# A change to a kernel

A Trainium2 kernel in raw Bass. Each change is traced through the code before it is run; then its result is given, and at the end why.

## The inputs

From the reference program:

~~~python
D_MODEL = 1024
BATCH = 1
SEQ = 512
DEPTH = 1
DEC_BATCH = 8
DEC_SEQ = 4
PAST_LEN = 2048
PAGE_SIZE = 128
N_HEADS = 8
HEAD_DIM = 64
D_ATTN = N_HEADS * HEAD_DIM
MOBA_BLOCK = 256
MOBA_TOPK = 3
Q_BLOCK = 128
N_GROUPS = 8
D_SGU = 512
GROUP_DIM = D_SGU // N_GROUPS
CHUNK = 128
N_BUCKETS = 32
MAX_DISTANCE = 128
EPS = 1e-6
LN_EPS = 1e-5
SPLIT_POINTS = (D_ATTN, 2 * D_ATTN, 3 * D_ATTN, 4 * D_ATTN, 4 * D_ATTN + D_SGU, 4 * D_ATTN + 2 * D_SGU, 4 * D_ATTN + 3 * D_SGU, 4 * D_ATTN + 3 * D_SGU + D_MODEL)
D_IN_PROJ = 4 * D_ATTN + 3 * D_SGU + 2 * D_MODEL
kernel_name = 'hybrid_moba_gmlp_decode_step'
_drawn_inputs = setup_inputs
def setup_inputs(seed: int = 0) -> dict:
    key = jax.random.key(seed)
    ks = jax.random.split(key, 18)
    n_pages = PAST_LEN // PAGE_SIZE
    n_used = DEC_BATCH * n_pages
    n_phys = (5 * n_used) // 4
    nrm = jax.random.normal
    f32 = jnp.float32
    x_prompt = nrm(ks[0], (BATCH, SEQ, D_MODEL), f32)
    x_sample = nrm(ks[1], (DEC_BATCH, DEC_SEQ, D_MODEL), f32)
    cache_k = nrm(ks[2], (DEPTH, n_phys, PAGE_SIZE, N_HEADS, HEAD_DIM), f32)
    cache_v = nrm(ks[3], (DEPTH, n_phys, PAGE_SIZE, N_HEADS, HEAD_DIM), f32)
    page_table = jax.random.permutation(ks[4], n_phys)[:n_used].reshape(DEC_BATCH, n_pages).astype(jnp.int32)
    rel_bias = 0.5 * nrm(ks[5], (N_BUCKETS, N_HEADS), f32)
    norm_g = 1.0 + 0.1 * nrm(ks[6], (DEPTH, D_MODEL), f32)
    w_in = nrm(ks[7], (DEPTH, D_MODEL, D_IN_PROJ), f32) * D_MODEL ** -0.5
    sgu_ln_g = 1.0 + 0.1 * nrm(ks[8], (DEPTH, D_SGU), f32)
    sgu_ln_b = 0.02 * nrm(ks[9], (DEPTH, D_SGU), f32)
    w_s = nrm(ks[10], (DEPTH, N_GROUPS, CHUNK, CHUNK), f32) * CHUNK ** -0.5
    b_s = 1.0 + 0.1 * nrm(ks[11], (DEPTH, N_GROUPS, CHUNK), f32)
    w_pa = nrm(ks[12], (DEPTH, D_ATTN, D_MODEL), f32) * D_ATTN ** -0.5
    w_pb = nrm(ks[13], (DEPTH, D_SGU, D_MODEL), f32) * D_SGU ** -0.5
    w_o = nrm(ks[14], (DEPTH, D_MODEL, D_MODEL), f32) * D_MODEL ** -0.5
    final_norm_g = 1.0 + 0.1 * nrm(ks[15], (D_MODEL,), f32)
    return {'x_prompt': x_prompt, 'x_sample': x_sample, 'cache_k': cache_k, 'cache_v': cache_v,
            'page_table': page_table, 'rel_bias': rel_bias, 'norm_g': norm_g, 'w_in': w_in,
            'sgu_ln_g': sgu_ln_g, 'sgu_ln_b': sgu_ln_b, 'w_s': w_s, 'b_s': b_s,
            'w_pa': w_pa, 'w_pb': w_pb, 'w_o': w_o, 'final_norm_g': final_norm_g}
def setup_inputs(seed=0):
    import zlib
    import numpy as np
    out = dict(_drawn_inputs(seed))
    spreads = {}
    factors = {'cache_k': 3.185, 'cache_v': 2.94, 'sgu_ln_b': 2.893, 'b_s': 2.74}
    for name, (base, spread) in spreads.items():
        noise = np.random.default_rng([zlib.crc32(name.encode()), seed]).standard_normal(out[name].shape)
        drawn = base * np.exp(spread * noise) if base else spread * noise
        out[name] = jnp.asarray(drawn.astype(out[name].dtype))
    for name, factor in factors.items():
        out[name] = (out[name] * factor).astype(out[name].dtype)
    return out
~~~

## The kernel

This version passes the check below. Parts that the changes do not touch are left out, as marked.

~~~python
import math
from contextlib import ExitStack
import numpy as np
import concourse.bass as bass
from concourse import mybir
F32 = mybir.dt.float32
F32R = mybir.dt.float32r
I32 = mybir.dt.int32
ALU = mybir.AluOpType
ACT = mybir.ActivationFunctionType
AX = mybir.AxisListType
P = 128
DM = 1024
SEQ = 512
NB = 8
TD = 4
NSR = NB * TD
ROWS = SEQ + NSR
HALF = ROWS // 2
KC = DM // P
NH = 8
HD = 64
DA = NH * HD
PAIRS = DA // P
# ... lines 25 to 27 left out
PAGES = NB * NPG
TOPK = 3
NBUCK = 32
# ... lines 31 to 36 left out
GELU_S = math.sqrt(0.044715)
VLEN = 384
KR = 5
# ... lines 40 to 45 stand in the diff
N_TILES = 60
GA, GB, GMA, GU, GV, GMB = 0, 4, 8, 16, 20, 16
PIECES = [(2 * i, 2 * i + 1) for i in range(6)] + [(12,), (13,), (14,), (15,)]
# ... lines 49 to 53 left out
def bucket(d):
# ... lines 55 to 57 left out
    half = NBUCK // 2
# ... lines 59 to 65 left out
C_ID, C_SUM, C_OWN, C_PAIR, C_TRI = 0, 128, 256, 260, 262
C_COLS = 326
# ... lines 68 to 95 left out
def matmuls_before(n):
    if n <= T_PB:
        return 2 * n
    return 2 * T_PB + 4 * min(n - T_PB, 8) + 2 * max(n - T_WO, 0)
# ... lines 100 to 110 left out
def build(nc, x_p, x_s, cache_k, cache_v, page_table, rel_bias, norm_g, w_in, ln_g, ln_b, w_s, b_s, w_pa, w_pb,
          w_o, fin_g, cst, ini, sgc, y_p, y_s, k_p, v_p, k_s, v_s, sgu_s):
    with ExitStack() as ctx:
        top = [(nc.sbuf_base + 31) // 32 * 32]
        def at(name, shape, dt, offset):
            return nc.alloc_sbuf_tensor_at(name, shape, dt, offset=offset)
        def sb(name, shape, dt=F32):
            size = 4 * int(np.prod(shape[1:]))
            off = top[0]
            top[0] += (size + 31) // 32 * 32
            return at(name, shape, dt, off)
        def sem(name):
            return ctx.enter_context(nc.semaphore(name))
# ... lines 124 to 131 stand in the diff
        KT = sb("KT", [P, KB, PAIRS, P])
        v_at = top[0]
        VRAW = sb("VRAW", [P, VR_, DA])
        qk_at = top[0]
        QT = sb("QT", [P, PAIRS, ROWS])
        KTS = sb("KTS", [P, PAIRS, ROWS])
        VROW = sb("VROW", [P, 4, DA])
        TPH = sb("TPH", [P, NH, 2 * P])
        APX = sb("APX", [P, 2, SEQ])
        APT = sb("APT", [P, 2, SEQ])
        g_at = top[0]
        G = sb("G", [P, 24, ROWS])
        TG = sb("TG", [P, 2, ROWS])
        CST = sb("CST", [P, C_COLS])
        PTB = sb("PTB", [1, PAGES], I32)
        QC = sb("QC", [P, NB, PAIRS, 32])
        LOCS = sb("LOCS", [32, NB, 32])
        B15 = at("B15", [P, P], F32, top[0] - 4 * NB * 32)[96:128, :]
        VS = sb("VS", [P, DA])
# ... lines 151 to 172 left out
        LMX0 = sb("LMX0", [P, NB])
        LMX = sb("LMX", [P, NB])
# ... lines 175 to 180 left out
        assert top[0] <= nc.sbuf_usable_end, (top[0], nc.sbuf_usable_end)
        o = g_at
        XR = at("XR", [P, 5, DM], F32, o); o += 5 * DM * 4
        GBC = at("GBC", [P, DM], F32, o); o += DM * 4
        JUNK = at("JUNK", [P, DM], F32, o); o += DM * 4
        INI = at("INI", [NBUCK, I_COLS], F32, o); o += I_COLS * 4
        TAB = at("TAB", [NBUCK, NH], F32, o); o += NH * 4
        TB = at("TB", [NBUCK, TD, P], F32, o); o += TD * P * 4
# ... lines 189 to 198 stand in the diff
        mh_at = o
        VEX = at("VEX", [P, 8, DA], F32, o)
        VN = at("VN", [P, 4, DA], F32, o); o += 4 * DA * 4
        VNS = at("VNS", [NSR, DA], F32, o); o += DA * 4
        WSR = at("WSR", [P, NH, P], F32, o); o += NH * P * 4
        TZ = at("TZ", [P, 2, PAIRS, P], F32, o - NH * P * 4)
        WST = at("WST", [P, NH, P], F32, o); o += NH * P * 4
        WSB = at("WSB", [NSR, NH, NSR], F32, o); o += NH * NSR * 4
        LNG = at("LNG", [P, DA], F32, mh_at - PAIRS * ROWS * 4)
        LNB = at("LNB", [P, DA], F32, mh_at - PAIRS * ROWS * 4 + DA * 4)
        BSB = at("BSB", [P, PAIRS, P], F32, o)
        SGC = at("SGC", [P, T_COLS], F32, o); o += PAIRS * P * 4
        BST = at("BST", [P, 2, 8], F32, o); o += 64
        assert o <= g_at, (o, g_at)
        MH = at("MH", [P, KC, ROWS], F32R, mh_at)
        ML = at("ML", [P, KC, ROWS], F32R, kv_at)
        assert kv_at + 4 * KC * ROWS <= v_at
        FX = [at(f"FX{r}", [P, DM], F32, (x_at + 8704 + 4096 * r) if r < 2 else (x_at + 17408 + 8704 + 4096 * (r - 2)) if r < 4 else v_at)
              for r in range(5)]
        FG = at("FG", [P, DM], F32, v_at + 4096)
        FJ = at("FJ", [P, DM], F32, g_at + GB * ROWS * 4)
        FT = 16
        BK = [ctx.enter_context(nc.psum_tensor(f"BK{i}", [P, 512], F32)) for i in range(8)]
        SCB, OUT = BK[4], BK[5]
# ... lines 223 to 228 stand in the diff
        vec_d = nc.dram_tensor("vec_scratch", [NH, VLEN], F32, kind="Internal").ap()
        x_ld = [sem(f"x_ld{r}") for r in range(5)]
        id_ld, cst_ld, ini_ld, pt_ld, g_ld, w0_ld = (sem(n) for n in ("id_ld", "cst_ld", "ini_ld", "pt_ld", "g_ld", "w0_ld"))
        gbc_pe, gbc_ok = sem("gbc_pe"), sem("gbc_ok")
        w_ld = [sem("w_ld0"), sem("w_ld1")]
        k_ld = [sem(f"k_ld{i}") for i in range(KR)]
        v_ld = [sem(f"v_ld{i}") for i in range(VR_ + 8)]
        zero_ok, ss_ok, ms_ok, rstd_ok, xn_ok = sem("zero_ok"), sem("ss_ok"), sem("ms_ok"), sem("rstd_ok"), sem("xn_ok")
        xt_pe, xt_hi, xt_lo = sem("xt_pe"), sem("xt_hi"), sem("xt_lo")
        tb_ok, tab_pe, tab_ok, vec_st, tph_ld = sem("tb_ok"), sem("tab_pe"), sem("tab_ok"), sem("vec_st"), sem("tph_ld")
        w_hi, w_lo, pj = sem("w_hi"), sem("w_lo"), sem("pj")
# ... lines 240 to 245 stand in the diff
        pt_pe, pt_ev, lm_pe, lm_ev = sem("pt_pe"), sem("pt_ev"), sem("lm_pe"), sem("lm_ev")
        pv_pe, lv_pe, ots_ok, ot_pe, ot_ev = sem("pv_pe"), sem("lv_pe"), sem("ots_ok"), sem("ot_pe"), sem("ot_ev")
        ps_pe, pm_ok, ae_ok, ap_ok, at_pe = sem("ps_pe"), sem("pm_ok"), sem("ae_ok"), sem("ap_ok"), sem("at_pe")
        a0_ok, a1_ok, av_pe, av_ev = sem("a0_ok"), sem("a1_ok"), sem("av_pe"), sem("av_ev")
        tg_ok, ge_act, ge_dve, ug_ok = sem("tg_ok"), sem("ge_act"), sem("ge_dve"), sem("ug_ok")
        sgw_ld, ln_ld, bs_ld = sem("sgw_ld"), sem("ln_ld"), sem("bs_ld")
        wst_pe, wst_ok, wsb_pe, wsb_ok = sem("wst_pe"), sem("wst_ok"), sem("wsb_pe"), sem("wsb_ok")
        vr_pe, vr_ev, var_ok, vrs_ok, vn_ok, sgu_st = (sem(n) for n in ("vr_pe", "vr_ev", "var_ok", "vrs_ok", "vn_ok", "sgu_st"))
        z_pe, z_ev, yb_ok, ybh_ok, ybl_ok = sem("z_pe"), sem("z_ev"), sem("yb_ok"), sem("ybh_ok"), sem("ybl_ok")
        ya_ok, yah_ok, yal_ok = sem("ya_ok"), sem("yah_ok"), sem("yal_ok")
        mix_ok, mx_hi, mx_lo = sem("mix_ok"), sem("mx_hi"), sem("mx_lo")
        fx_ld, fg_ld, fr_pe, h_ok, fsa_ok, fma_ok, fss_ok, fms_ok, frs_ok, fy_ok, y_st = (sem(n) for n in (
            "fx_ld", "fg_ld", "fr_pe", "h_ok", "fsa_ok", "fma_ok", "fss_ok", "fms_ok", "frs_ok", "fy_ok", "y_st"))
        dchain = sem("dchain")
# ... lines 260 to 272 left out
        def _(sp):
            def load_w(m):
                wait(sp, w_lo, 2 * m - 2)
                slot = m % 2
                if 2 * m >= T_WO:
                    c = (m - T_WO // 2) * 2 * P
                    sp.dma_start(WRAW[:, slot], w_o[0, :, c:c + 2 * P].rearrange("(k p) n -> p k n", p=P)).then_inc(w_ld[slot], 16)
                elif 2 * m >= T_PB:
                    src = w_pb if 2 * m < T_PA else w_pa
                    for x in range(2):
# ... lines 283 to 289 stand in the diff
                sp.dma_start(XR[:, r, :], x_p[0, r * P:(r + 1) * P, :]).then_inc(x_ld[r], 16)
            sp.dma_start(GROW[:], norm_g).then_inc(g_ld, 16)
            load_x(0)
            sp.dma_start(CST[:, 0:P], cst[:, 0:P]).then_inc(id_ld, 16)
# ... lines 294 to 296 left out
            sp.dma_start(WRAW[:, 0, :, 0:P], w_in[0, :, c:c + P].rearrange("(k p) n -> p k n", p=P)).then_inc(w0_ld, 16)
            load_x(3)
            sp.dma_start(XR[0:NSR, 4, :], x_s.rearrange("b t d -> (b t) d")).then_inc(x_ld[4], 16)
            sp.dma_start(WRAW[:, 0, :, P:2 * P], w_in[0, :, c + P:c + 2 * P].rearrange("(k p) n -> p k n", p=P)).then_inc(w_ld[0], 16)
# ... lines 301 to 303 left out
            sp.dma_start(CST[:, P:], cst[:, P:]).then_inc(cst_ld, 16)
# ... lines 305 to 313 left out
            def load_v(i):
# ... lines 315 to 320 left out
                dst = VRAW[:, place, :] if place < VR_ else VEX[:, place - VR_, :]
                sp.dma_start(dst, cache_v[0, bass.ds(page, 1)].rearrange("a p h d -> (a p) (h d)")).then_inc(v_ld[place], 16)
# ... lines 323 to 331 left out
            for t in range(STEPS):
# ... lines 333 to 348 left out
                if t == 134:
                    sp.wait_ge(pj, matmuls_before(T_PB))
                    for r in range(4):
                        sp.dma_start(FX[r][:], x_p[0, r * P:(r + 1) * P, :]).then_inc(fx_ld, 16)
                if t == 83:
# ... lines 354 to 356 left out
                    sp.dma_start(LNG[:], bass.AP(ln_g.tensor, ln_g.offset, [[0, P], [1, DA]])).then_inc(ln_ld, 16)
                    sp.dma_start(LNB[:], bass.AP(ln_b.tensor, ln_b.offset, [[0, P], [1, DA]])).then_inc(ln_ld, 16)
                if t == 92:
                    sp.wait_ge(wsb_ok, 1)
                    for e in range(2):
                        sp.dma_start(BSB[e * HD:(e + 1) * HD], bass.AP(b_s.tensor, b_s.offset + e * P, [[0, HD], [2 * P, PAIRS], [1, P]])).then_inc(bs_ld, 16)
            for m in range(26, N_TILES // 2):
                load_w(m)
                if m == 26:
                    sp.wait_ge(pv_pe, PAGES)
                    sp.dma_start(FX[4][0:NSR, :], x_s.rearrange("b t d -> (b t) d")).then_inc(fx_ld, 16)
                    sp.dma_start(FG[:], bass.AP(fin_g.tensor, fin_g.offset, [[0, P], [1, DM]])).then_inc(fg_ld, 16)
            for r in range(5):
                sp.wait_ge(fy_ok, r + 1)
                if r < 4:
                    sp.dma_start(y_p[0, r * P:(r + 1) * P, :], FX[r][:]).then_inc(y_st, 16)
                else:
# ... lines 374 to 380 stand in the diff
            def half(n, h, XA=XH, XB=XL):
                if h == 0:
                    pe.wait_ge(w_lo, n + 1)
                wait(pe, pj_ev[h], evictions_before(n))
                cols = slice(h * HALF, (h + 1) * HALF)
                for i in range(KC):
                    k = MIXED[i] if n >= T_WO else i
                    if n == T_WO and i == 0:
                        pe.wait_ge(mx_lo, 6)
                    if n == T_WO and i == 6:
                        pe.wait_ge(mx_lo, 8 + 2 * h)
                    for w, x in ((WH, XA), (WH, XB), (WL, XA)):
                        last = mm(BK[h][:, 0:HALF], w[:, n % 2, k, :], x[:, k, cols], start=(i == 0 and w is WH and x is XA),
                                  stop=(i == KC - 1 and w is WL))
                    if i == KC - 1:
                        last.then_inc(pj, 1)
                    yield
            def branch(n, x, h, u, XA, XB):
                if u % 4 == 0:
                    pe.wait_ge(w_lo, n + 1)
                if u < 2:
                    pe.wait_ge(pj_ev[u], T_PB)
# ... lines 403 to 407 left out
                cols = slice(h * HALF, (h + 1) * HALF)
                for k in range(4):
# ... lines 410 to 412 left out
                    if k == 3:
                        last.then_inc(pj, 1)
                    yield
            def run(g, steps=99):
                for _ in range(steps):
                    if next(g, 0) == 0:
                        break
# ... lines 420 to 430 left out
            def turn_x(u):
                r, kk = u // 2, u % 2
                n = P if r < 4 else NSR
                wait(pe, xn_ok, r + 1)
                if u >= 6:
                    pe.wait_ge(xt_lo, u - 5)
                for j in range(4):
                    k = 4 * kk + j
                    last = pe.transpose(TX[u][:, j * n:(j + 1) * n], XR[0:n, r, k * P:(k + 1) * P], IDN[0:n, 0:n])
                last.then_inc(xt_pe, 1)
            def rows(n):
                i = n - 4
                pe.wait_ge(pj_ev[0], n + 1)
# ... lines 444 to 450 stand in the diff
            def early(n, h):
                pe.wait_ge(w_hi, n + 1)
                cols = slice(h * HALF, (h + 1) * HALF)
                for w, x in ((WH, XH), (WL, XH), (WH, XL)):
                    if w is WL:
                        pe.wait_ge(w_lo, n + 1)
                    if x is XL and n == 0:
                        pe.wait_ge(xt_lo, 10 if h else 6)
                    for k in range(KC):
                        if w is WH and x is XH and n == 0 and k % 4 == 0:
                            pe.wait_ge(xt_hi, (9 if h else 5) + k // 4)
                        last = mm(EARLY[n][h][:, 0:HALF], w[:, n % 2, k, :], x[:, k, cols], start=(k == 0 and w is WH and x is XH),
                                  stop=(k == KC - 1 and x is XL))
                        if k == KC - 1 and x is XL:
                            last.then_inc(pj, 1)
# ... lines 466 to 470 left out
            run(early(0, 0))
            first = early(1, 0)
            run(first, 16)
            turn_x(6)
            turn_x(7)
            run(first)
            turn_x(8)
# ... lines 478 to 484 stand in the diff
                    pe.wait_ge(tb_ok, 1)
                    for t in range(TD):
                        mm(BK[2][:, 0:P], TB[:, t, :], INI[:, I_E15 + t * P:I_E15 + (t + 1) * P], start=(t == 0), stop=(t == 3))
                    for t in range(TD):
                        mm(BK[3][0:32, 0:32], TB[:, t, 0:32], INI[:, I_ELOC + t * 32:I_ELOC + (t + 1) * 32], start=(t == 0), stop=(t == 3))
# ... lines 490 to 510 stand in the diff
                        pe.wait_ge(gm_ev, i // 16)
                    if i >= 20 and i % 16 == 4:
                        pe.wait_ge(pt_ev, i // 16)
# ... lines 514 to 519 left out
                for c in range(PAIRS):
# ... lines 521 to 640 left out
            def filling():
# ... lines 642 to 650 left out
                for u in range(16):
                    n, x, h = unit_of(u)
                    if u < 2:
                        pe.wait_ge(yal_ok, PAIRS + u)
                    yield from branch(n, x, h, 16 + u, XH, XL)
            fill = filling()
            for t in range(STEPS):
                if t % 16 == 1 and t > 16 and t < 144:
                    gate_sums(t // 16 - 1, t)
                if t < PAGES:
# ... lines 661 to 667 stand in the diff
                    if t == values_step(q):
                        for v in range(4 * q, 4 * q + 4):
                            page_values(v)
# ... lines 671 to 676 left out
                if t == 139:
                    turn_out(NB - 1, t)
# ... lines 679 to 694 left out
            def out_rows(u):
                kk, r = u // 5, u % 5
# ... lines 697 to 703 left out
            for n in range(T_WO, N_TILES):
                run(half(n, 0, MH, ML))
                second = half(n, 1, MH, ML)
                if n == T_WO + 4:
                    pe.wait_ge(pj_ev[0], evictions_before(n))
                    pe.wait_ge(pj_ev[1], evictions_before(n))
                    for u in range(5):
                        out_rows(u)
                if n == N_TILES - 1:
                    run(second, 4)
                    pe.wait_ge(pj_ev[0], evictions_before(N_TILES))
                    out_rows(5)
                    out_rows(6)
                run(second)
            pe.wait_ge(pj_ev[1], evictions_before(N_TILES))
# ... lines 719 to 721 left out
        def _(act):
            def copy(o, i):
                return act.activation(o, i, ACT.Copy)
            def split_hi(n):
                m = n // 2
                if n == 0:
                    act.wait_ge(w0_ld, 16)
# ... lines 729 to 734 stand in the diff
                act.wait_ge(x_ld[r], 16)
                wait(act, ss_ok, r)
                act.activation(JUNK[0:n], XR[0:n, r, :], ACT.Square, accum_out=SS[0:n, r:r + 1]).then_inc(ss_ok, 1)
            def x_hi(r):
                n = P if r < 4 else NSR
                for kk in range(2):
                    u = 2 * r + kk
                    act.wait_ge(xt_pe, u + 1)
                    copy(XH[:, 4 * kk:4 * kk + 4, r * P:r * P + n], TX[u][:, 0:4 * n].rearrange("p (k n) -> p k n", k=4)).then_inc(xt_hi, 1)
            squares(0)
            act.wait_ge(gbc_pe, 1)
            copy(GBC[:, 512:DM], BK[3][:]).then_inc(gbc_ok, 1)
# ... lines 747 to 749 left out
            split_hi(0)
            x_hi(1)
            x_hi(2)
            split_hi(1)
            squares(3)
            squares(4)
            x_hi(3)
            x_hi(4)
            for h in range(2):
                for n in range(2):
                    act.wait_ge(pj, 2 * h + n + 1)
# ... lines 761 to 777 stand in the diff
                copy(KT[:, i % KB], BK[2][:].rearrange("p (c n) -> p c n", c=PAIRS)).then_inc(kt_act, 1)
            def evict(n, h):
                act.wait_ge(pj, 2 * n + h + 1)
                cols = slice(h * HALF, (h + 1) * HALF)
                src = BK[h][:, 0:HALF]
                if T_GA <= n < T_GMA or T_GB <= n < T_GMB:
                    if T_GB <= n < T_GB + 2 and h == 0:
                        act.wait_ge(ge_dve, 14 + 2 * (n - T_GB))
# ... lines 786 to 793 stand in the diff
                elif n < T_GB:
                    copy(G[:, GU + n - T_GU, cols], src).then_inc(pj_ev[h], 1)
                else:
# ... lines 797 to 801 left out
                    act.activation(G[:, GMB + j, cols], src, ACT.Tanh, scale=0.5).then_inc(pj_ev[h], 1)
            def gelu_square(g):
                n = T_GV + g
                src = G[:, (GV if g < 4 else GU) + g % 4]
                act.wait_ge(pj_ev[0], n + 1)
                act.wait_ge(pj_ev[1], n + 1)
                wait(act, ge_dve, 2 * g - 2)
                act.activation(TG[:, g % 2], src, ACT.Square, scale=GELU_S).then_inc(ge_act, 1)
# ... lines 810 to 812 left out
            def exponentials(b):
# ... lines 814 to 819 left out
                act.activation(SCL[:], LOCS[:, b, :], ACT.Exp, bias=NEGM[0:32, :], scale=1.0 / UNIT, accum_out=L2[0:32, 4:5]).then_inc(ex_ok, 1)
            def probs_out(b):
                act.wait_ge(pt_pe, b + 1)
                copy(PT[:], BK[2][:].rearrange("p (x n) -> p x n", x=4)).then_inc(pt_ev, 1)
# ... lines 824 to 830 left out
            def prompt_out(i):
# ... lines 832 to 834 left out
                copy(APT[:, 0, 0:n], BK[6][:, 0:n]).then_inc(a0_ok, 1)
            def mix_high(m):
                n, x, h = unit_of(PIECES[m][0])
                j = mix_column(mix_tile(n), x)
                cols = slice(h * HALF, (h + len(PIECES[m])) * HALF)
# ... lines 840 to 843 left out
            for t in range(STEPS):
# ... lines 845 to 866 left out
                if t == 111:
                    act.wait_ge(yb_ok, 5)
                    copy(YBH[:], G[:, GB:GB + 4, :]).then_inc(ybh_ok, 1)
                if 133 <= t < 133 + PAIRS:
                    c = t - 133
                    act.wait_ge(av_ev, 16)
                    act.wait_ge(pj, matmuls_before(T_PB))
                    copy(XH[:, c, 0:SEQ], G[:, GA + c, 0:SEQ]).then_inc(yah_ok, 1)
                if t == 141:
                    act.wait_ge(ya_ok, 1)
                    copy(XH[:, 0:4, SEQ:ROWS], G[:, GA:GA + 4, SEQ:ROWS]).then_inc(yah_ok, 1)
# ... lines 878 to 884 left out
            def squares_of(r, kk, done):
                n = P if r < 4 else NSR
                act.wait_ge(h_ok, 5 * kk + r + 1)
                wait(act, done, r)
                half = slice(512 * kk, 512 * kk + 512)
                act.activation(FJ[0:n, half], FX[r][0:n, half], ACT.Square, accum_out=SS[0:n, 8 * kk + r:8 * kk + r + 1]).then_inc(done, 1)
            for n in range(T_WO, N_TILES):
                if n + 1 < N_TILES:
                    split_hi(n + 1)
                for h in range(2):
                    if n == N_TILES - 1 and h == 1:
                        squares_of(0, 1, fss_ok)
                    act.wait_ge(pj, matmuls_before(n) + h + 1)
                    copy(G[:, FT + n - T_WO, h * HALF:(h + 1) * HALF], BK[h][:, 0:HALF]).then_inc(pj_ev[h], 1)
# ... lines 899 to 903 left out
        def _(dve):
            chain = [0]
            def link(ins):
                ins.then_inc(dchain, 1)
                chain[0] += 1
                dve.wait_ge(dchain, chain[0])
            def f32(t):
# ... lines 911 to 916 stand in the diff
            dve.memset(NHALF[:], -0.5).then_inc(zero_ok, 1)
            dve.memset(TB[:], 0.0).then_inc(zero_ok, 1)
            dve.memset(QC[:], 0.0).then_inc(zero_ok, 1)
            dve.memset(PLT[:], 0.0).then_inc(zero_ok, 1)
            dve.memset(L2[:], 0.0).then_inc(zero_ok, 1)
            dve.memset(LMX0[:], 0.0).then_inc(zero_ok, 1)
# ... lines 923 to 925 left out
            def mean_square(r):
                n = P if r < 4 else NSR
                dve.wait_ge(ss_ok, r + 1)
                dve.tensor_scalar(MS[0:n, r:r + 1], SS[0:n, r:r + 1], 1.0 / DM, EPS, ALU.mult, ALU.add).then_inc(ms_ok, 1)
# ... lines 930 to 936 left out
            def x_lo(r):
                n = P if r < 4 else NSR
                for kk in range(2):
                    u = 2 * r + kk
                    dve.wait_ge(xt_hi, u + 1)
                    dst = slice(r * P, r * P + n)
                    dve.tensor_tensor(XL[:, 4 * kk:4 * kk + 4, dst], TX[u][:, 0:4 * n].rearrange("p (k n) -> p k n", k=4),
                                      f32(XH[:, 4 * kk:4 * kk + 4, dst]), ALU.subtract).then_inc(xt_lo, 1)
# ... lines 945 to 950 left out
            dve.wait_ge(w_lo, 1)
            split_lo(1)
            for r in range(3, 5):
                mean_square(r)
# ... lines 955 to 960 stand in the diff
                last = dve.tensor_copy(TB[:, t, t:t + 125:4].rearrange("p (g h) -> p g h", g=4),
                                       bass.AP(tab.tensor, tab.offset, [list(tab.ap[0]), [0, 4], [1, NH]]))
            last.then_inc(tb_ok, 1)
            def rows_out(n):
# ... lines 965 to 977 stand in the diff
                    for e in range(2):
# ... lines 979 to 994 stand in the diff
                    dve.tensor_copy(B15, BK[2][96:128, 0:P])
                    src = BK[3][0:32, 0:32]
                    dve.tensor_tensor(LOCS[:], bass.AP(src.tensor, src.offset, [list(src.ap[0]), [0, NB], [1, 32]]),
                                      INI[:, I_LOCM:I_LOCM + 256].rearrange("p (b n) -> p b n", b=NB), ALU.add)
                    dve.tensor_tensor(VEC[:], BK[3][0:NH, 64:64 + VLEN], INI[0:NH, I_VMASK:I_VMASK + VLEN], ALU.add).then_inc(tab_ok, 1)
            def page_out(i):
                dve.wait_ge(kt_pe, i + 1)
                wait(dve, sc_pe, (i - KB) // 4 + 1)
                dve.tensor_copy(KT[:, i % KB], BK[3][:].rearrange("p (c n) -> p c n", c=PAIRS)).then_inc(kt_dve, 1)
# ... lines 1004 to 1010 stand in the diff
                dve.scalar_tensor_tensor(out=G[:, g, cols], in0=TG[:, n % 2, cols], scalar=1.0, in1=BK[h][:, 0:HALF], op0=ALU.add,
                                         op1=ALU.mult).then_inc(pj_ev[h], 1)
            def gelu_inner(g):
                src = G[:, (GV if g < 4 else GU) + g % 4]
                dve.wait_ge(ge_act, 2 * g + 1)
                dve.scalar_tensor_tensor(out=TG[:, g % 2], in0=TG[:, g % 2], scalar=1.0, in1=src, op0=ALU.add, op1=ALU.mult).then_inc(ge_dve, 1)
            def gelu_outer(g):
                src = G[:, (GV if g < 4 else GU) + g % 4]
                dve.wait_ge(ge_act, 2 * g + 2)
                dve.scalar_tensor_tensor(out=src, in0=TG[:, g % 2], scalar=1.0, in1=src, op0=ALU.add, op1=ALU.mult).then_inc(ge_dve, 1)
            def gate_product(c):
                dve.wait_ge(pj_ev[0], T_GB + c + 1)
                dve.wait_ge(pj_ev[1], T_GB + c + 1)
# ... lines 1024 to 1075 left out
            def sample_out(b):
                dve.wait_ge(ot_pe, b + 1)
                src = BK[2][:, 0:P]
                for e in range(2):
                    rr = slice(e * HD, (e + 1) * HD)
# ... lines 1081 to 1083 left out
            def prompt_max(i):
# ... lines 1085 to 1089 left out
                for e in range(2):
                    bk = BK[6 + e]
                    bias = TPH[:, 2 * c + e, 0:w]
                    add = dve.tensor_tensor(bk[:, n - w:n], bk[:, n - w:n], bass.AP(bias.tensor, bias.offset + w - 1, [list(bias.ap[0]), [-1, w]]), ALU.add)
# ... lines 1094 to 1129 left out
            def norm_rows(r):
                n = P if r < 4 else NSR
                bk = BK[6 + r % 2]
                dst = VN[:, r, :] if r < 4 else VNS[:]
# ... lines 1134 to 1139 left out
                dve.scalar_tensor_tensor(out=dst, in0=bk[0:n, :], scalar=BST[0:n, 1, 0:1], in1=LNG[0:n], op0=ALU.subtract, op1=ALU.mult).then_inc(vr_ev, 1)
            def norm_scale(r):
                n = P if r < 4 else NSR
                dst = VN[:, r, :] if r < 4 else VNS[:]
                dve.wait_ge(vrs_ok, r + 1)
                dve.wait_ge(vr_ev, r + 1)
                dve.scalar_tensor_tensor(out=dst, in0=dst, scalar=RSTD[0:n, r:r + 1], in1=LNB[0:n], op0=ALU.mult, op1=ALU.add).then_inc(vn_ok, 1)
            def spatial(r):
# ... lines 1148 to 1152 left out
                if r < 4:
                    tz, gb = TZ[:, r % 2], G[:, GB:GB + 4, r * P:(r + 1) * P]
                    dve.tensor_tensor(tz, bk[:].rearrange("p (c n) -> p c n", c=PAIRS), BSB[:], ALU.add).then_inc(z_ev, 1)
                else:
                    tz, gb = TZ[:, 0, :, 0:32], G[:, GB:GB + 4, SEQ:ROWS]
                    bsv = BSB[:, :, 0:TD]
                    dve.tensor_tensor(tz.rearrange("p c (b t) -> p c b t", t=TD), bk[:, 0:128].rearrange("p (c b t) -> p c b t", c=PAIRS, t=TD),
                                      bass.AP(bsv.tensor, bsv.offset, [list(bsv.ap[0]), [P, PAIRS], [0, NB], [1, TD]]), ALU.add).then_inc(z_ev, 1)
                dve.wait_ge(z_ev, r + 1)
                dve.scalar_tensor_tensor(out=gb, in0=tz, scalar=0.5, in1=gb, op0=ALU.mult, op1=ALU.mult).then_inc(yb_ok, 1)
            def mixed_b(e):
                n, x, h = T_PB + e // 4, e % 4 // 2, e % 2
                dve.wait_ge(pj, matmuls_before(T_PB) + e + 1)
                g = G[:, GMB + mix_column(mix_tile(n), x), h * HALF:(h + 1) * HALF]
                dve.scalar_tensor_tensor(out=g, in0=g, scalar=1.0, in1=MB[e % 4][:, 0:HALF], op0=ALU.add, op1=ALU.mult).then_inc(mb_ev[e % 4], 1)
            def mixed_a(m):
                for e in PIECES[m]:
                    n, x, h = unit_of(e)
                    j = mix_column(mix_tile(n), x)
                    dve.wait_ge(pj, matmuls_before(T_PA) + e + 1)
# ... lines 1173 to 1176 left out
                    dve.scalar_tensor_tensor(out=g, in0=g, scalar=1.0, in1=MB[e % 4][:, 0:HALF], op0=ALU.add, op1=ALU.mult).then_inc(mb_ev[e % 4], 1)
# ... lines 1178 to 1180 left out
                cols = slice(h * HALF, (h + len(PIECES[m])) * HALF)
                g = G[:, GMA + j, cols]
                dve.tensor_tensor(g, g, G[:, GMB + j, cols], ALU.add).then_inc(mix_ok, 1)
            def mix_low(m):
                n, x, h = unit_of(PIECES[m][0])
                j = mix_column(mix_tile(n), x)
                cols = slice(h * HALF, (h + len(PIECES[m])) * HALF)
                dve.wait_ge(mx_hi, m + 1)
# ... lines 1189 to 1196 stand in the diff
                if t % 4 == 0 and 4 <= t <= PAGES:
                    page_sums(t // 4 - 1)
                if t % 16 == 4 and t >= 20 and t < 144:
# ... lines 1200 to 1212 left out
                if t == 140:
                    sample_out(NB - 1)
                    dve.wait_ge(ot_ev, NB)
                    dve.tensor_tensor(G[:, GA:GA + 4, SEQ:ROWS], G[:, GA:GA + 4, SEQ:ROWS], ATS[:], ALU.mult).then_inc(ya_ok, 1)
                if t == 142:
                    dve.wait_ge(yah_ok, PAIRS + 1)
                    dve.tensor_tensor(XL[:, 0:4, SEQ:ROWS], G[:, GA:GA + 4, SEQ:ROWS], f32(XH[:, 0:4, SEQ:ROWS]), ALU.subtract).then_inc(yal_ok, 1)
# ... lines 1220 to 1264 left out
            def residual(u):
                kk, r = u // 5, u % 5
# ... lines 1267 to 1278 left out
            for r in range(5):
                n = P if r < 4 else NSR
                dve.wait_ge(fsa_ok, r + 1)
                dve.tensor_scalar(MS[0:n, 8 + r:9 + r], SS[0:n, r:r + 1], 1.0 / DM, EPS, ALU.mult, ALU.add).then_inc(fma_ok, 1)
            def final_square(r):
# ... lines 1284 to 1286 left out
                dve.scalar_tensor_tensor(out=MS[0:n, r:r + 1], in0=SS[0:n, 8 + r:9 + r], scalar=1.0 / DM, in1=MS[0:n, 8 + r:9 + r], op0=ALU.mult,
                                         op1=ALU.add).then_inc(fms_ok, 1)
# ... lines 1289 to 1307 left out
        def _(pool):
            def f32(t):
                return t.bitcast(F32)
            def inverse_root(r, ready, done):
                n = P if r < 4 else NSR
# ... lines 1313 to 1316 left out
            for r in range(5):
                inverse_root(r, ms_ok, rstd_ok)
                if r == 2:
                    pool.wait_ge(w_hi, 1)
                    pool.tensor_tensor(WL[:, 0], WRAW[:, 0, :, 0:P], f32(WH[:, 0]), ALU.subtract).then_inc(w_lo, 1)
            pool.wait_ge(tab_ok, 1)
# ... lines 1323 to 1335 stand in the diff
            pool.dma_start(sgu_s.rearrange("a b t d -> (a b t) d"), VNS[:]).then_inc(sgu_st, 16)
            for r in range(5):
                inverse_root(r, fms_ok, frs_ok)
_INS = ["x_prompt", "x_sample", "cache_k", "cache_v", "page_table", "rel_bias", "norm_g", "w_in", "sgu_ln_g", "sgu_ln_b",
        "w_s", "b_s", "w_pa", "w_pb", "w_o", "final_norm_g"]
_OUTS = [(1, SEQ, DM), (NB, TD, DM), (1, 1, SEQ, NH, HD), (1, 1, SEQ, NH, HD), (1, NB, TD, NH, HD), (1, NB, TD, NH, HD), (1, NB, TD, DA)]
# ... lines 1342 to 1356 left out
~~~

## The check

Each version is built for the chip and then run in the instruction-level simulator with its race detector on. The run must end, and the outputs must be finite and agree with the reference within bounds. A version can fail by a data race, a semaphore race, a deadlock, NaN or inf, wrong values, a read of memory that it has not written, or a refusal by the build. The simulator fills memory that was never written with NaN and refuses most reads of bytes that still belong to an earlier tile.

## Change 1, to the kernel above

~~~diff
--- before.py
+++ after.py
@@ -40,6 +40,7 @@
 VR_ = 4
 KB = 6
 N_QKV = 12
+T_V = 8
 T_GA, T_GMA, T_GV, T_GU, T_GB, T_GMB, T_PB, T_PA, T_WO = 12, 16, 24, 28, 32, 36, 44, 48, 52
 COLUMN = (list(range(0, 12)) + list(range(12, 16)) + list(range(28, 36)) + list(range(20, 24))
           + list(range(16, 20)) + list(range(24, 28)) + list(range(36, 44)))
@@ -124,8 +125,11 @@
         x_at = top[0]
         XH = sb("XH", [P, KC, ROWS], F32R)
         XL = sb("XL", [P, KC, ROWS], F32R)
+        wraw_at = top[0]
         WRAW = sb("WRAW", [P, 2, KC, 2 * P])
+        wh_at = top[0]
         WH = sb("WH", [P, 2, KC, P], F32R)
+        wl_at = top[0]
         WL = sb("WL", [P, 2, KC, P], F32R)
         kv_at = top[0]
         KRAW = sb("KRAW", [P, KR, DA])
@@ -189,10 +193,14 @@
         VEC = at("VEC", [NH, VLEN], F32, o); o += VLEN * 4
         GROW = at("GROW", [1, DM], F32, o); o += DM * 4
         ONE = at("ONE", [1, P], F32, o); o += P * 4
+        XS = at("XS", [P, KC, NSR], F32, o); o += KC * NSR * 4
+        PSV = at("PSV", [P, DA], F32, o); o += DA * 4
         assert o <= g_at + 24 * ROWS * 4
         RS = at("RS", [P, 4, 4, P], F32, g_at + GB * ROWS * 4)
-        VT = at("VT", [P, 2, ROWS], F32, g_at + GMA * ROWS * 4)
         RSS = at("RSS", [NSR, 4, P], F32, g_at + (GMA + 2) * ROWS * 4)
+        WV = at("WV", [P, 2, 4, DA], F32, wraw_at)
+        VH = at("VH", [P, 2, 2, DA], F32R, wh_at)
+        VL = at("VL", [P, 2, 2, DA], F32R, wl_at)
         o = qk_at
         YBH = at("YBH", [P, PAIRS, ROWS], F32R, o); o += PAIRS * ROWS * 4
         YBL = at("YBL", [P, PAIRS, ROWS], F32R, o); o += PAIRS * ROWS * 4
@@ -223,6 +231,7 @@
         MB = [BK[0], BK[1], BK[6], BK[7]]
         TX = [BK[i] for i in (4, 5, 6, 7, 3, 1, 4, 5, 6, 7)]
         EARLY = [[BK[0], BK[1]], [BK[2], BK[3]]]
+        VB = [BK[0], BK[2], BK[3], BK[1]]
         IDN = CST[:, C_ID:C_ID + P]
         SUM = CST[:, C_SUM:C_SUM + P]
         TRI = CST[:, C_TRI:C_TRI + 64].rearrange("p (n m) -> p n m", n=8)
@@ -240,6 +249,7 @@
         pj_ev = [sem("pj_ev0"), sem("pj_ev1")]
         mb_ev = [sem(f"mb_ev{i}") for i in range(4)]
         rows_pe, rs_ev, rs_st, qc_ok = sem("rows_pe"), sem("rs_ev"), sem("rs_st"), sem("qc_ok")
+        xs_ok, v_pe, v_act, v_dve, vp_pe, vp_ok, vs_pe, vs_ok = (sem(n) for n in ("xs_ok", "v_pe", "v_act", "v_dve", "vp_pe", "vp_ok", "vs_pe", "vs_ok"))
         loc_pe, loc_ok, lmx_pe, lmx_ok = sem("loc_pe"), sem("loc_ok"), sem("lmx_pe"), sem("lmx_ok")
         kt_pe, kt_act, kt_dve, sc_pe = sem("kt_pe"), sem("kt_act"), sem("kt_dve"), sem("sc_pe")
         r_ok, gm_pe, gm_ev, eb_ok, ex_ok = sem("r_ok"), sem("gm_pe"), sem("gm_ev"), sem("eb_ok"), sem("ex_ok")
@@ -283,7 +293,12 @@
                         c = m % 2 * 4 * P + x * 2 * P
                         sp.dma_start(WRAW[:, slot, 4 * x:4 * x + 4, :],
                                      src[0, :, c:c + 2 * P].rearrange("(k p) n -> p k n", p=P)).then_inc(w_ld[slot], 16)
+                elif T_V <= 2 * m < N_QKV:
+                    kh = m - T_V // 2
+                    sp.dma_start(WV[:, slot], w_in[0, kh * 4 * P:(kh + 1) * 4 * P, 2 * DA:3 * DA].rearrange("(k p) n -> p k n", p=P)).then_inc(w_ld[slot], 16)
                 else:
+                    if N_QKV <= 2 * m < N_QKV + 4:
+                        sp.wait_ge(vp_pe, m - N_QKV // 2 + 1)
                     c = COLUMN[2 * m] * P
                     sp.dma_start(WRAW[:, slot], w_in[0, :, c:c + 2 * P].rearrange("(k p) n -> p k n", p=P)).then_inc(w_ld[slot], 16)
             def load_x(r):
@@ -374,7 +389,7 @@
                     sp.dma_start(y_s.rearrange("b t d -> (b t) d"), FX[4][0:NSR, :]).then_inc(y_st, 16)
             sp.wait_ge(y_st, 16 * 5)
             sp.wait_ge(sgu_st, 16)
-            sp.wait_ge(rs_st, 16 * 16)
+            sp.wait_ge(rs_st, 16 * 10)
         @block.tensor
         def _(pe):
             mm = pe.matmul
@@ -444,7 +459,7 @@
                 pe.wait_ge(pj_ev[1], n + 1)
                 wait(pe, rs_ev, i - 1)
                 bp, bs = BK[4 + 2 * (i % 2)], BK[5 + 2 * (i % 2)]
-                src = KTS[:, n - 4] if n < 8 else VT[:, n % 2]
+                src = KTS[:, n - 4]
                 for r in range(4):
                     pe.transpose(bp[:, r * P:(r + 1) * P], src[:, r * P:(r + 1) * P], IDN)
                 pe.transpose(bs[0:NSR, 0:P], src[:, SEQ:ROWS], IDN).then_inc(rows_pe, 1)
@@ -478,7 +493,7 @@
             turn_x(9)
             run(early(0, 1))
             run(early(1, 1))
-            for n in range(2, N_QKV):
+            for n in range(2, T_V):
                 first = half(n, 0)
                 run(first)
                 if n == 3:
@@ -490,21 +505,56 @@
                     mm(BK[3][0:NH, 64:64 + VLEN], TAB[:], INI[:, I_EVEC:I_EVEC + VLEN], start=True, stop=True).then_inc(tab_pe, 1)
                 if n - 1 >= 4:
                     rows(n - 1)
-                if n == 9:
+                run(half(n, 1))
+            def v_step(n, kk, rr):
+                k = 2 * (n - T_V) + kk
+                for w, x in ((VH, XH), (VH, XL), (VL, XH)):
+                    for r in rr:
+                        last = mm(VB[r][:], x[:, k, r * P:(r + 1) * P], w[:, n % 2, kk, :], start=(k == 0 and w is VH and x is XH),
+                                  stop=(k == KC - 1 and w is VL))
+                return last
+            def v_samples(kh):
+                for j in range(4):
+                    last = mm(BK[6][32 * j:32 * j + 32, :], XS[:, 4 * kh + j, :], WV[:, kh, j, :], start=(kh == 0), stop=(kh == 1))
+                last.then_inc(vp_pe, 1)
+            pe.wait_ge(tab_ok, 1)
+            for n in range(T_V, N_QKV):
+                pe.wait_ge(w_lo, n + 1)
+                if n == N_QKV - 1:
+                    for r in range(4):
+                        for kk in range(2):
+                            last = v_step(n, kk, (r,))
+                        if r < 3:
+                            last.then_inc(v_pe, 1)
+                    last.then_inc(pj, 2)
+                    break
+                for kk in range(2):
+                    if n == T_V and kk == 0:
+                        pe.wait_ge(pj_ev[0], T_V)
+                        pe.wait_ge(pj_ev[1], T_V)
+                    v_step(n, kk, range(4)).then_inc(pj, 1)
+                if n == T_V:
+                    rows(T_V - 1)
                     pe.wait_ge(qc_ok, 4)
-                    pe.wait_ge(tab_ok, 1)
+                    pe.wait_ge(rs_ev, 3)
                     for b in range(NB):
                         for c in range(PAIRS):
-                            last = mm(BK[3][0:32, b * 32:(b + 1) * 32], QC[:, b, c, :], KTS[:, c, SEQ:ROWS], start=(c == 0), stop=(c == PAIRS - 1))
+                            last = mm(BK[4][0:32, b * 32:(b + 1) * 32], QC[:, b, c, :], KTS[:, c, SEQ:ROWS], start=(c == 0), stop=(c == PAIRS - 1))
                     last.then_inc(loc_pe, 1)
-                if n == N_QKV - 1:
+                if n == T_V + 1:
+                    pe.wait_ge(rs_ev, 4)
+                    pe.wait_ge(xs_ok, 2)
+                    v_samples(0)
+                if n == T_V + 2:
+                    v_samples(1)
                     pe.wait_ge(loc_ok, 1)
                     pe.wait_ge(cst_ld, 16)
-                    mm(BK[2][:, 0:NB], SUM, LMX0[:], start=True, stop=True).then_inc(lmx_pe, 1)
-                run(half(n, 1))
+                    mm(BK[5][:, 0:NB], SUM, LMX0[:], start=True, stop=True).then_inc(lmx_pe, 1)
             pe.wait_ge(lmx_ok, 1)
             def turn_page(i):
                 pe.wait_ge(k_ld[i % KR], 16 * (i // KR + 1))
+                if i < 2:
+                    pe.wait_ge((v_dve, v_act)[i], 1)
                 if i % 2 == 0:
                     wait(pe, kt_act, i // 2)
                     if i >= 18 and i % 16 == 2:
@@ -661,7 +711,8 @@
                     turn_page(t)
                 run(fill, 2)
                 if t == 0:
-                    rows(N_QKV - 1)
+                    pe.wait_ge(vp_ok, 1)
+                    mm(BK[7][0:NSR, :], CST[:, C_SUM:C_SUM + NSR], PSV[:], start=True, stop=True).then_inc(vs_pe, 1)
                 if t % 4 == 0 and 4 <= t <= PAGES:
                     page_scores(t // 4 - 1)
                 for q in range(NPG * NB // 4):
@@ -729,6 +780,9 @@
                 else:
                     act.wait_ge(w_ld[m % 2], w_need(m))
                 wait(act, pj, 3 if n == 2 else matmuls_before(n - 1) if n > 1 else 0)
+                if T_V <= n < N_QKV:
+                    copy(VH[:, n % 2], WV[:, m % 2, n % 2 * 2:n % 2 * 2 + 2, :]).then_inc(w_hi, 1)
+                    return
                 copy(WH[:, n % 2], WRAW[:, m % 2, :, n % 2 * P:(n % 2 + 1) * P]).then_inc(w_hi, 1)
             def squares(r):
                 n = P if r < 4 else NSR
@@ -761,17 +815,22 @@
                     copy(QT[:, n, h * HALF:(h + 1) * HALF], EARLY[n][h][:, 0:HALF]).then_inc(pj_ev[h], 1)
                     if h == 1:
                         split_hi(n + 2)
-            for n in range(2, N_QKV):
+            for n in range(2, T_V):
                 for h in range(2):
                     act.wait_ge(pj, 2 * n + h + 1)
-                    if n == 8 and h == 0:
-                        act.wait_ge(xt_lo, 10)
-                    if n >= 10:
-                        act.wait_ge(rows_pe, n - 5)
                     cols = slice(h * HALF, (h + 1) * HALF)
-                    dst = QT[:, n, cols] if n < 4 else KTS[:, n - 4, cols] if n < 8 else VT[:, n % 2, cols]
+                    dst = QT[:, n, cols] if n < 4 else KTS[:, n - 4, cols]
                     copy(dst, BK[h][:, 0:HALF]).then_inc(pj_ev[h], 1)
                 split_hi(n + 2)
+            for n in range(T_V + 2, N_QKV + 1):
+                split_hi(n)
+            act.wait_ge(vp_pe, 2)
+            copy(PSV[:], BK[6][:]).then_inc(vp_ok, 1)
+            act.wait_ge(v_pe, 1)
+            copy(VROW[:, 0, :], VB[0][:]).then_inc(pj_ev[0], N_QKV - T_V)
+            act.wait_ge(v_pe, 3)
+            copy(VROW[:, 2, :], VB[2][:]).then_inc(v_act, 1)
+            split_hi(N_QKV + 1)
             def page_out(i):
                 act.wait_ge(kt_pe, i + 1)
                 wait(act, sc_pe, (i - KB) // 4 + 1)
@@ -786,8 +845,8 @@
                     act.activation(TG[:, n % 2, cols], src, ACT.Tanh, scale=0.5).then_inc(tg_ok, 1)
                 elif n < T_GV:
                     if n == T_GMA and h == 0:
-                        act.wait_ge(rs_st, 16 * 16)
-                        act.wait_ge(rs_ev, 8)
+                        act.wait_ge(rs_st, 16 * 10)
+                        act.wait_ge(rs_ev, 4)
                     act.activation(G[:, GMA + n - T_GMA, cols], src, ACT.Tanh, scale=0.5).then_inc(pj_ev[h], 1)
                 elif n < T_GU:
                     copy(G[:, GV + n - T_GV, cols], src).then_inc(pj_ev[h], 1)
@@ -911,6 +970,9 @@
                 return t.bitcast(F32)
             def split_lo(n):
                 dve.wait_ge(w_hi, n + 1)
+                if T_V <= n < N_QKV:
+                    dve.tensor_tensor(VL[:, n % 2], WV[:, n // 2 % 2, n % 2 * 2:n % 2 * 2 + 2, :], f32(VH[:, n % 2]), ALU.subtract).then_inc(w_lo, 1)
+                    return
                 dve.tensor_tensor(WL[:, n % 2], WRAW[:, n // 2 % 2, :, n % 2 * P:(n % 2 + 1) * P], f32(WH[:, n % 2]), ALU.subtract).then_inc(w_lo, 1)
             dve.memset(ONE[:], 1.0).then_inc(zero_ok, 1)
             dve.memset(VS[:], 0.0).then_inc(zero_ok, 1)
@@ -955,6 +1017,8 @@
                 normalise(r)
             x_lo(3)
             x_lo(4)
+            for kk in range(2):
+                dve.tensor_copy(XS[:, 4 * kk:4 * kk + 4, :], TX[8 + kk][:, 0:4 * NSR].rearrange("p (k n) -> p k n", k=4)).then_inc(xs_ok, 1)
             dve.wait_ge(ini_ld, 32)
             tab = TAB[:]
             for t in range(TD):
@@ -965,13 +1029,8 @@
                 i = n - 4
                 bp, bs = BK[4 + 2 * (i % 2)], BK[5 + 2 * (i % 2)]
                 dve.wait_ge(rows_pe, i + 1)
-                if n < 8:
-                    dve.tensor_copy(RS[:, n % 4], bp[:].rearrange("p (r n) -> p r n", r=4))
-                    dve.tensor_copy(RSS[:, n % 4], bs[0:NSR, 0:P]).then_inc(rs_ev, 1)
-                else:
-                    vc = slice((n - 8) * P, (n - 7) * P)
-                    dve.tensor_copy(VROW[:, :, vc], bp[:].rearrange("p (r n) -> p r n", r=4))
-                    dve.tensor_copy(VS[0:NSR, vc], bs[0:NSR, 0:P]).then_inc(rs_ev, 1)
+                dve.tensor_copy(RS[:, n % 4], bp[:].rearrange("p (r n) -> p r n", r=4))
+                dve.tensor_copy(RSS[:, n % 4], bs[0:NSR, 0:P]).then_inc(rs_ev, 1)
             for n in range(N_QKV):
                 if n < 4:
                     dve.wait_ge(pj_ev[1], n + 1)
@@ -979,16 +1038,20 @@
                         rr = slice(e * HD, (e + 1) * HD)
                         last = dve.tensor_copy(QC[rr, :, n, 8 * n + 4 * e:8 * n + 4 * e + 4], QT[rr, n, SEQ:ROWS].rearrange("p (b t) -> p b t", t=TD))
                     last.then_inc(qc_ok, 1)
-                if n - 1 >= 4:
+                if 4 <= n - 1 < T_V:
                     rows_out(n - 1)
-                if n == 10:
+                if n == T_V + 1:
                     dve.wait_ge(loc_pe, 1)
                     dve.wait_ge(tab_ok, 1)
-                    link(dve.tensor_tensor(LOCS[:], BK[3][0:32, 0:256].rearrange("p (b n) -> p b n", b=NB), LOCS[:], ALU.add))
+                    link(dve.tensor_tensor(LOCS[:], BK[4][0:32, 0:256].rearrange("p (b n) -> p b n", b=NB), LOCS[:], ALU.add))
                     dve.tensor_reduce(LMX0[0:32, :], LOCS[:], AX.X, ALU.max).then_inc(loc_ok, 1)
                 if n == N_QKV - 1:
                     dve.wait_ge(lmx_pe, 1)
-                    dve.tensor_copy(LMX[:], BK[2][:, 0:NB]).then_inc(lmx_ok, 1)
+                    dve.tensor_copy(LMX[:], BK[5][:, 0:NB]).then_inc(lmx_ok, 1)
+                    dve.wait_ge(v_pe, 2)
+                    dve.tensor_copy(VROW[:, 1, :], VB[1][:]).then_inc(v_dve, 1)
+                    dve.wait_ge(pj, matmuls_before(N_QKV))
+                    dve.tensor_copy(VROW[:, 3, :], VB[3][:]).then_inc(pj_ev[1], N_QKV - T_V)
                 split_lo(n + 2)
                 if n == 1:
                     dve.wait_ge(tab_pe, 1)
@@ -1004,7 +1067,7 @@
             def silu(n, h):
                 k = n - T_GA if n < T_GMA else 4 + n - T_GB
                 if n == T_GB and h == 0:
-                    dve.wait_ge(rs_st, 16 * 16)
+                    dve.wait_ge(rs_st, 16 * 10)
                 dve.wait_ge(tg_ok, 2 * k + h + 1)
                 cols = slice(h * HALF, (h + 1) * HALF)
                 g = (GA + n - T_GA) if n < T_GMA else (GB + n - T_GB)
@@ -1189,8 +1252,9 @@
                 dve.tensor_tensor(ML[:, j, cols], G[:, GMA + j, cols], f32(MH[:, j, cols]), ALU.subtract).then_inc(mx_lo, 1)
             for t in range(STEPS):
                 n = N_QKV + t // 4
-                if t == 0:
-                    rows_out(N_QKV - 1)
+                if t == 1:
+                    dve.wait_ge(vs_pe, 1)
+                    dve.tensor_copy(VS[0:NSR, :], BK[7][0:NSR, :]).then_inc(vs_ok, 1)
                 if t % 4 == 0 and 4 <= t <= 128:
                     if T_GA <= n - 1 < T_GMA or T_GB <= n - 1 < T_GMB:
                         silu(n - 1, 1)
@@ -1323,13 +1387,18 @@
             pool.dma_start(vec_d, VEC[:]).then_inc(vec_st, 16)
             pool.wait_ge(vec_st, 16)
             pool.dma_start(TPH[:], bass.AP(vec_d.tensor, vec_d.offset + 1, [[1, P], [VLEN, NH], [1, 2 * P]])).then_inc(tph_ld, 16)
-            for n in range(4, N_QKV):
+            for n in range(4, T_V):
                 pool.wait_ge(rs_ev, n - 4 + 1)
-                to_p, to_s = ((k_p, k_s), (v_p, v_s))[n // 4 - 1]
                 cols = slice(n % 4 * P, (n % 4 + 1) * P)
-                by_rows, by_sample = (RS[:, n % 4], RSS[:, n % 4]) if n < 8 else (VROW[:, :, cols], VS[0:NSR, cols])
-                pool.dma_start(to_p[0, 0].rearrange("(r p) h d -> p r (h d)", p=P)[:, :, cols], by_rows).then_inc(rs_st, 16)
-                pool.dma_start(to_s[0].rearrange("b t h d -> (b t) (h d)")[:, cols], by_sample).then_inc(rs_st, 16)
+                pool.dma_start(k_p[0, 0].rearrange("(r p) h d -> p r (h d)", p=P)[:, :, cols], RS[:, n % 4]).then_inc(rs_st, 16)
+                pool.dma_start(k_s[0].rearrange("b t h d -> (b t) (h d)")[:, cols], RSS[:, n % 4]).then_inc(rs_st, 16)
+            pool.wait_ge(v_act, 1)
+            pool.wait_ge(v_dve, 1)
+            pool.wait_ge(pj_ev[0], N_QKV)
+            pool.wait_ge(pj_ev[1], N_QKV)
+            pool.dma_start(v_p[0, 0].rearrange("(r p) h d -> p r (h d)", p=P), VROW[:]).then_inc(rs_st, 16)
+            pool.wait_ge(vs_ok, 1)
+            pool.dma_start(v_s[0].rearrange("b t h d -> (b t) (h d)"), VS[0:NSR, :]).then_inc(rs_st, 16)
             for r in range(5):
                 inverse_root(r, var_ok, vrs_ok)
             pool.wait_ge(vn_ok, 5)
~~~

### Trace

1. Hunks in order.
   - Constants: `T_V = 8`.
   - SBUF: `XS` and `PSV` are added after `ONE`. `WV` aliases WRAW, `VH` aliases WH and `VL` aliases WL. `VT` is gone. `VB = [BK0, BK2, BK3, BK1]`.
   - Semaphores: eight new ones, xs_ok to vs_ok.
   - SP: m=4,5 load V weights as [P,4,512]. m=6,7 also wait on vp_pe. The end wait becomes rs_st 160.
   - PE: half-tiles run for n=2..7. `v_step` covers n=8..11, `v_samples` writes BK6, loc moves to BK4, lmx to BK5, and the sample sum goes to BK7 at t=0. turn_page gets v_dve/v_act waits.
   - ACT: V splits, the PSV copy, VROW 0 and 2, and the GMA guard counts.
   - DVE: V splits, XS copies, moved loc/lmx reads, VROW 1 and 3, and VS at t=1.
   - Pool: four K store pairs, then v_p and v_s.

2. Sizes of the aliases. WV is 2·4·512·4 = 16384 bytes and WRAW is 2·8·256·4 = 16384. VH is 2·2·512·4 = 8192 and WH is 2·8·128·4 = 8192, so slot n%2 covers the same 4096 bytes in both. The same holds for VL and WL.

3. Space under `assert o <= g_at + 24 * ROWS * 4` (52224 bytes). Without INI the sum is 20480+4096+4096+32+2048+1536+4096+512+1024+2048 = 39968. The INI fields visible in the code (512+128+384+256+384 = 1664 columns) add 6656, giving 46624. I_COLS itself is left out, but it would have to exceed 3064 to fail. On the visible fields XS and PSV land in G columns 20 and 21, first written by tile 24, long after the PE read at t=0.

4. Are the V indices right? Tile n uses k = 2(n-8)+kk. n=8 takes WV[slot 0, chunks 0:2], k=0,1. n=9 takes slot 0 chunks 2:4, k=2,3. n=11 takes slot 1 chunks 2:4, k=6,7. The load takes rows kh·512 on and columns 1024:1536, which COLUMN 8..11 named before. The output is x columns r·128 as rows and 512 V columns, exactly one bank. `start` is true only at k=0 with VH,XH, once per bank. `stop` falls on VL at k=7. Each bank holds one group.

5. Slot reuse. `split_hi(8)` waits pj 14, so tile 6 is done with slot 0. `split_hi(10)` waits 18 and tile 8 gives its two increments, one per kk. `split_hi(12)` waits 22, `split_hi(13)` waits 24, and tile 11 adds `then_inc(pj, 2)`. This matches matmuls_before(12)=24. Steps of 2 and 4 on compute semaphores: the Trainium skill's overview says compute semaphores go by 1, while its DMA text speaks of larger increments only for DMAs. Nothing printed shows a refusal, so some risk remains.

6. Raw weights against v_samples. Loading m=6 over slot 0 waits w_lo 10 and `vp_pe` 1; m=7 waits w_lo 12 and vp_pe 2. v_samples(0) reads slot 0 after PE has met w_lo 10, and v_samples(1) reads slot 1 after w_lo 11. Those reach the loads through w_hi and w_ld. Both slots are held until read.

7. Banks at tile 8. BK0 and BK1 are freed by pj_ev ≥ 8 on both. BK2 and BK3 last held early tile 1 (counted in pj_ev) and the tables. `pe.wait_ge(tab_ok, 1)` stands before the loop and follows the DVE reads of both banks.

8. Rows, loc, lmx. rows(7) has i=3, uses BK6/BK7 and waits rs_ev 2. loc writes BK4, last read by rows_out(6), and `pe.wait_ge(rs_ev, 3)` covers it. lmx writes BK5, covered by the same count. v_samples(0) writes BK6 after rs_ev 4. page_scores reuses BK4, and page_values BK5, only after loc_ok and lmx_ok.

9. Is XS read from TX[8], TX[9] before rows(5) overwrites BK6/BK7? xt_lo 10 fires ahead of the XS copies, so it does not protect them. PE reaches rows(5) inside n=6, after half(6,0) waited w_lo 7. split_lo(6) runs at DVE n=4, behind the XS copies in that FIFO queue. PE also waits tb_ok, issued after them. The window is shut.

10. Sample sum. For j, BK6 partitions 32j..32j+31 receive chunks j and 4+j. The PSUM page puts the written bits per bank and quadrant, so four starts in four quadrants do not clear each other. All 128 partitions are written before `copy(PSV[:], BK[6][:])`. The operands are XS F32 and WV F32, consistent. The final matmul uses SUM columns 0:32. SUM's contents are in left-out lines; its use on LMX0, whose rows 32 and up are zero, to spread 32 rows over 128 partitions implies ones where p and m agree modulo 32. That is the needed sum over j.

11. Deadlock walk.
   - PE n=8 needs w_lo 9 (DVE n=6). DVE n=8 needs rows_pe 4 (PE after tile 8).
   - PE n=9 needs w_lo 10 (DVE n=7) and rs_ev 4 (DVE n=8, before split_lo(10)).
   - DVE n=9 needs loc_pe, given at PE n=8. PE n=10 needs w_lo 11 (DVE n=8) and loc_ok (DVE n=9).
   - PE n=11 needs w_lo 12 (DVE n=9, after w_hi 12 at pj 20).
   - DVE n=10 needs w_hi 13: pj 22 and load m=6, whose vp_pe 1 came at PE n=9.
   - DVE n=11 needs lmx_pe, v_pe 2 and pj 24, none depending on it. ACT needs vp_pe 2, v_pe 1, v_pe 3, then pj 24.
   No cycle appears.

12. Evictions of V. v_pe 1,2,3 correspond to BK0, BK2, BK3. ACT reads BK0 at 1 and BK3 at 3; DVE reads BK2 at 2 and BK1 at pj 24. turn_page(0) writes BK2 behind v_dve and turn_page(1) writes BK3 behind v_act. Tile 12 in BK0/BK1 waits pj_ev 12, reached by 8+4 on each. Could two engines' increments on pj_ev[1] confuse a wait? ACT's first eight precede pj 24, which DVE waits on, and tile 12's increment needs PE past its wait for 12. The order is fixed.

13. VS and BK7. PE writes BK7 at t=0 after vp_ok; rs_ev 4 had freed it. DVE copies at t=1 after vs_pe. PE has no printed wait on vs_ok, but later kt_dve increments follow the copy in DVE's queue. The next BK7 writer and PE's first VS reader after the copy are in left-out lines. The previous VS write sat at t=0, so the shift is one step.

14. Stores. 4·2+2 = 10 DMAs, so 160 in all three waits. Pool waits v_act, v_dve and both pj_ev 12 before VROW, and vs_ok before VS. The ACT guard at tile 16 waits 160, and vs_ok came at t=1. VROW[:] as [P,4,512] matches the v_p view. The removed xt_lo 10 and rows_pe waits served only VT.

15. Forecast. No fault follows from the printed lines. The riskiest new access is the XS read of BK6/BK7, closed by w_lo 7 and tb_ok. What remains is the unseen next use of BK7, the SUM contents, and increments above 1. The change is expected to pass.

Verdict before the run: it passes the check (chance of passing: 81 in 100).

### Result

The version passed the check. It also gave the right result on a Trainium2 chip.

## Why change 1 passed

A near version failed with a data race:

~~~text
PsumBankConflict: PSUM bank conflict (core 0): DVE READ(BK6) and the earlier Activation READ(BK6) both use PSUM bank 6, partitions 0-31, and nothing orders them: the earlier instruction is Activation instruction #19 and engine DVE is only synchronized with Activation instructions through #17.
Prior Instruction I-8191 : ACT Activation out=[dt.float32@XS_110_set:[[256, 128], [1, 128]]] in=[dt.float32@BK6_set:[[512, 128], [1, 128]], 0, 1, 0] func=ActivationFunctionType.Copy  update:S[xs_ok]++1
[cut]
~~~

From that version to this one:

~~~diff
--- before.py
+++ after.py
@@ -810,6 +810,4 @@
             x_hi(3)
             x_hi(4)
-            for kk in range(2):
-                copy(XS[:, 4 * kk:4 * kk + 4, :], TX[8 + kk][:, 0:4 * NSR].rearrange("p (k n) -> p k n", k=4)).then_inc(xs_ok, 1)
             for h in range(2):
                 for n in range(2):
@@ -973,4 +971,7 @@
             def split_lo(n):
                 dve.wait_ge(w_hi, n + 1)
+                if T_V <= n < N_QKV:
+                    dve.tensor_tensor(VL[:, n % 2], WV[:, n // 2 % 2, n % 2 * 2:n % 2 * 2 + 2, :], f32(VH[:, n % 2]), ALU.subtract).then_inc(w_lo, 1)
+                    return
                 dve.tensor_tensor(WL[:, n % 2], WRAW[:, n // 2 % 2, :, n % 2 * P:(n % 2 + 1) * P], f32(WH[:, n % 2]), ALU.subtract).then_inc(w_lo, 1)
             dve.memset(ONE[:], 1.0).then_inc(zero_ok, 1)
@@ -1017,4 +1018,6 @@
             x_lo(3)
             x_lo(4)
+            for kk in range(2):
+                dve.tensor_copy(XS[:, 4 * kk:4 * kk + 4, :], TX[8 + kk][:, 0:4 * NSR].rearrange("p (k n) -> p k n", k=4)).then_inc(xs_ok, 1)
             dve.wait_ge(ini_ld, 32)
             tab = TAB[:]
~~~

The most fragile spot is the source of `XS`. `TX[8]` and `TX[9]` are BK6 and BK7, which ACT reads in `x_hi(4)` and DVE reads in `x_lo(4)`.

In the near version ACT also ran `copy(XS[:, 4 * kk:4 * kk + 4, :], TX[8 + kk]...)` directly after `x_hi(4)`. The DVE read in `x_lo` waits only `dve.wait_ge(xt_hi, u + 1)`, which is 9 for BK6. That orders it behind the `x_hi` read, but not behind the later XS copy. The message fits: the earlier access is the ACT copy that updates `xs_ok`, instruction #19, and DVE is synchronized only through #17. The DVE read is likely the first one of `x_lo(4)`.

The rule comes from the PSUM skill page and the message: two engines may not use one bank and quadrant at once, two reads included.

Here the XS copies are on DVE after `x_lo(4)`. Its waits for `xt_hi` 9 and 10 order both ACT reads before them, and DVE's strict FIFO queue keeps its own reads in turn. PE's overwrite in `rows(5)` is held by `pe.wait_ge(w_lo, n + 1)` at n=6 and by `tb_ok`.

The near version's `split_lo` also lacks the VL branch. A refused read in the check, or wrong V values on a chip, is likely from that.

The trace in hindsight. The forecast was right. Step 9 treats the deciding place and correctly closes the PE overwrite: w_lo 7 comes from split_lo(6) at DVE n=4, behind the XS copies. It asks only about that overwrite. The collision of an ACT read with a DVE read, which broke the near version, was never tested; `xt_hi` 9 and 10 close it.

The result settles the doubts on increments of 2 and 4 in step 5, on I_COLS in step 3 and on SUM's contents in step 10. Step 10 inferred SUM from its use on LMX0. Step 13 rested partly on left-out lines for the next BK7 writer and PE's first VS reader after the copy.

To carry over. When a change adds another read of a PSUM bank that two engines already read, check that each pair of reads on different engines is ordered by a semaphore, not only that the next write waits. A wait on the first engine's earlier read does not cover a read it issues afterwards.
